# A change to a kernel

A Trainium2 kernel in raw Bass. Each change is traced through the code before it is run; then its result is given, and at the end why.

## The inputs

From the reference program:

~~~python
D_MODEL = 1024
BATCH = 1
SEQ = 1024
DEPTH = 1
CHUNK = 64
Q_BLOCK = 128
EPS = 1e-6
MIX_WIDTH = D_MODEL
SB_HEAD_DIM = 64
SB_HEADS = (MIX_WIDTH // 2) // SB_HEAD_DIM
SB_WIDTH = SB_HEADS * SB_HEAD_DIM
MLA_V = 64
MLA_HEADS = (MIX_WIDTH - SB_WIDTH) // MLA_V
MLA_WIDTH = MLA_HEADS * MLA_V
MLA_NOPE = 64
MLA_ROPE = 32
MLA_Q_RANK = 384
MLA_KV_RANK = 256
ROPE_THETA = 10000.0
IN_SPLITS = (SB_WIDTH, SB_WIDTH, SB_WIDTH, MLA_Q_RANK, MLA_KV_RANK, MLA_ROPE)
IN_WIDTH = sum(IN_SPLITS)
MEM_TOKENS = 256
MEM_HEADS = 4
MEM_HEAD_DIM = D_MODEL // MEM_HEADS
N_GROUPS = 4
EXPERTS_PER_GROUP = 4
N_EXPERTS = N_GROUPS * EXPERTS_PER_GROUP
EXPERT_TOP_K = 2
EXPERT_FF = 512
kernel_name = "hybrid_stickbreak_mla_mem_hmoe_layer"
~~~

The reference program's inputs, by name, type and shape:

~~~text
x: float32 [1, 1024, 1024]
mem: float32 [1, 256, 1024]
positions: int32 [1, 1024]
norm_mix_g: float32 [1024]
w_in: float32 [1024, 2208]
mla_q_norm_g: float32 [384]
w_uq: float32 [384, 768]
mla_kv_norm_g: float32 [256]
w_ukv: float32 [256, 1024]
mla_qn_g: float32 [64]
mla_qr_g: float32 [32]
mla_kn_g: float32 [64]
mla_kr_g: float32 [32]
sb_out_g: float32 [512]
mla_out_g: float32 [512]
w_o: float32 [1024, 1024]
norm_mem_g: float32 [1024]
mem_src_g: float32 [1024]
w_mq: float32 [1024, 1024]
w_mkv: float32 [1024, 2048]
mem_qhead_g: float32 [256]
mem_khead_g: float32 [256]
w_mo: float32 [1024, 1024]
norm_moe_g: float32 [1024]
w_group: float32 [1024, 4]
b_group: float32 [4]
w_router: float32 [1024, 16]
b_router: float32 [16]
w_gate: float32 [16, 1024, 512]
w_up: float32 [16, 1024, 512]
w_down: float32 [16, 512, 1024]
~~~

## The kernel

This version passes the check below. Parts that the changes do not touch are left out, as marked.

~~~python
import math
import numpy as np
import concourse.bass as bass
from concourse import mybir
from contextlib import ExitStack
F32 = mybir.dt.float32
F32R = mybir.dt.float32r
BF16 = mybir.dt.bfloat16
I32 = mybir.dt.int32
ACT = mybir.ActivationFunctionType
ALU = mybir.AluOpType
AX = mybir.AxisListType
P = 128
SEQ, DM, MEM = 1024, 1024, 256
T, DC, MT = SEQ // P, DM // P, MEM // P
# ... lines 16 to 22 left out
SBW = HEADS * HD
# ... lines 24 to 28 left out
NE, FF = NG * EG, 512
FC = FF // P
GRP = 4
UNITS = {"sb": [(p, g) for g in (1, 0) for p in range(PAIRS)], "mla": [(p, g) for g in (0, 1) for p in range(PAIRS)]}
N_UNITS = 2 * PAIRS
ROWS = 2 * GRP
TAIL = 32
STRIPS = P // TAIL
# ... lines 37 to 43 stand in the diff
PARTS = 4
BIG = 64.0
class Steps:
    def __init__(self, eng, own):
        self.eng, self.own, self.counts, self.last = eng, own, {}, None
    def __call__(self, ins, sem=None):
        sem = self.own if sem is None else sem
        self.counts[sem.name] = self.counts.get(sem.name, 0) + 1
        ins.then_inc(sem, 1)
        self.last = (sem, self.counts[sem.name])
# ... lines 54 to 75 stand in the diff
    return GRP * (UNITS[kind][u][1] + 1)
GROUPS = (("w_v", 2 * SBW, SBW), ("w_q", 0, SBW), ("w_k", SBW, SBW), ("w_cq", MLA0, QR), ("w_ckv", MLA0 + QR, KVR + ROPE),
# ... lines 78 to 110 left out
    def add(kind, key, engine, n=2):
# ... lines 112 to 162 left out
def moe_layer(nc, x, mem, positions, norm_mix_g, w_in, mla_q_norm_g, w_uq, mla_kv_norm_g, w_ukv,
# ... lines 164 to 178 left out
    tn_dram = nc.dram_tensor("tn_rows", [SEQ, DM], F32).ap()
    ctx = ExitStack()
    with ctx:
# ... lines 182 to 188 left out
        def over(name, dt, at, *dims):
            assert at + math.prod(dims) <= ARENA
            return nc.alloc_sbuf_tensor_at(name, [P, *dims], dt, offset=base + 4 * at)
        psum = ctx.enter_context(nc.psum_tensor("psum", [P, 8, 512], F32))
        def cut(at, *dims):
            n = math.prod(dims)
            assert at + n <= ARENA
            v = arena[:, at:at + n]
            if len(dims) == 2:
                v = v.rearrange("p (a b) -> p a b", a=dims[0])
            elif len(dims) == 3:
                v = v.rearrange("p (a b c) -> p a b c", a=dims[0], b=dims[1])
            return v
# ... lines 202 to 257 left out
        p_short, at = {}, 44288
# ... lines 259 to 290 left out
        stage = (over("gate_stage", F32, 24576, DC, FF), over("up_stage", F32, 36864, DC, FF),
# ... lines 292 to 306 left out
        place = cut(41312, T, NE)
# ... lines 308 to 314 left out
        above = cut(42384, NE, T - 1)
# ... lines 316 to 319 left out
        ident = small("ident", [P, P])
        before = small("before", [P, P])
# ... lines 322 to 326 left out
        lane = rtmp[:, 2, :]
# ... lines 328 to 367 left out
        STRIP = 32
# ... lines 369 to 374 left out
        extra = cut(48768, NE)
# ... lines 376 to 381 left out
        adrf = cut(49824, 4, 2 * T)
        tokf = small("tokf", [P, T])
        tok1 = small("tok1", [P, T])
        thr = small("thr", [P, T - 1])
        nums = small("nums", [P, 2 * NE], I32)
# ... lines 387 to 393 stand in the diff
        table_t = cut(9404, 3 * NT)
        pads_t = cut(9452, NT)
# ... lines 396 to 402 stand in the diff
        differs = cut(9888, SLOTS - 1)[0:1, :]
# ... lines 404 to 414 stand in the diff
        pad_row = small("pad_row", [P, 1])
        tiny = singles[:, 3:4]
# ... lines 417 to 433 left out
        s_te = {"act": sem("transposition_bank_emptied_by_act"), "dve": sem("transposition_bank_emptied_by_dve")}
# ... lines 435 to 509 left out
        s_tab = sem("table_product")
        s_lane = sem("table_numbers_made")
        s_ab = sem("token_marks_ready")
        s_idx = sem("token_table_ready")
# ... lines 514 to 518 left out
        s_go = sem("gather_allowed")
        s_ic = sem("slot_indices_ready")
        s_xg = sem("slot_rows_gathered")
        s_xt = sem("slot_rows_transposed")
        s_xh = sem("slot_rows_high_ready")
        s_xl = sem("slot_rows_rest_ready")
        s_gf = sem("gate_product")
        s_ua = sem("up_product")
        s_xgt = sem("tail_rows_gathered")
        s_si = sem("silu_ready")
        s_h = sem("expert_hidden_ready")
        s_ht = sem("expert_hidden_transposed")
        s_hth = sem("expert_hidden_high_ready")
        s_htl = sem("expert_hidden_rest_ready")
        s_y = sem("down_product")
        s_yo = sem("down_copied")
        s_ys = sem("sums_begun")
        s_ya = sem("expert_rows_added")
# ... lines 537 to 543 left out
        def bank(i):
            return psum[:, i, :]
# ... lines 546 to 563 left out
        def _(sp):
# ... lines 565 to 663 left out
            for j in range(T):
# ... lines 665 to 669 left out
                sp.dma_start(tn_dram[rows(ORDER[j]), :], tn).then_inc(s_tnd, 16)
# ... lines 671 to 675 left out
            n_slots = sp.value_load(ends_i[0:1, NE - 1:NE], min_val=NE, max_val=SLOTS - 1)
# ... lines 677 to 679 left out
            def next_weights_behind_tail(part, rests_done, tail_made, e, new):
                if part == 1:
                    sp.wait_ge(s_ua, tail_made)
                sp.wait_ge(s_lo[part], rests_done)
                if part != 1:
                    sp.wait_ge((s_gf, s_ua, s_y)[part], tail_made)
# ... lines 686 to 693 left out
            def loads(slot, tail, tail_next):
                e, new = plan(slot.at(1, 0, 1))
                if tail:
                    next_weights_behind_tail(2, slot.at(2, 0, 2), slot.at(2, 1, 1), e, new)
                else:
# ... lines 699 to 705 stand in the diff
                    for part in range(2):
# ... lines 707 to 719 stand in the diff
        @block.gpsimd
        def _(pool):
# ... lines 722 to 808 left out
            def pick(column, n):
                pool.tensor_copy(idx[:, 0:n], idx_all[:, column, 0:n].rearrange("p a b -> p (a b)")).then_inc(s_ic, 1)
# ... lines 811 to 827 stand in the diff
            do(pool.tensor_tensor(is_home, slotf[0:1, 0:NE].unsqueeze(2).to_broadcast([1, NE, NE]),
                                  home[0:1, :].unsqueeze(1).to_broadcast([1, NE, NE]), ALU.subtract))
            do(pool.tensor_tensor(is_over, slotf[0:1, NE:SLOTS].unsqueeze(2).to_broadcast([1, SLOTS - NE, NE]),
                                  ends[0:1, :].unsqueeze(1).to_broadcast([1, SLOTS - NE, NE]), ALU.subtract))
# ... lines 832 to 850 left out
            do.settle()
            do(pool.tensor_scalar(newt[0:1, 1:SLOTS], differs, 0.0, 1.0, ALU.is_equal, ALU.is_lt), s_plan)
            pool.wait_ge(s_idx, 1)
            pool.wait_ge(s_xt, 2)
# ... lines 855 to 893 stand in the diff
            with nc.allow_non_contiguous_dma(reason="small gain vectors laid along the partitions"):
                act.dma_start(gx[:, :], norm_mix_g.rearrange("(c p) -> p c", p=P)).then_inc(s_gx, 16)
                act.dma_start(gmem[:, :], mem_src_g.rearrange("(c p) -> p c", p=P)).then_inc(s_gcol, 16)
            def empty(key, dst, src):
# ... lines 898 to 948 left out
            def down_turned(kind, i):
                j = ROUND[(kind, i, 0)]
                act.wait_ge(s_t, j + 1)
                first, n = (0, 3) if kind == "cq" else (3, 2)
# ... lines 953 to 1286 left out
            def rows_high(slot):
                for half in range(2):
                    act.wait_ge(s_xt, slot.at(2, 1, 1 + half))
                    act.activation(xT[0][:, 4 * half:4 * half + 4, :].rearrange("p a b -> p (a b)"), bank(half),
                                   ACT.Copy).then_inc(s_xh, 1)
# ... lines 1292 to 1296 left out
            n_slots = act.value_load(ends_i[0:1, NE - 1:NE], min_val=NE, max_val=SLOTS - 1)
            def plain_slot(slot, then):
                act.wait_ge(s_gf, slot.at(1, 1, 1))
                act.activation(hrow, bank(2), ACT.Silu).then_inc(s_si, 1)
                high(slot, 2)
                for half in range(2):
                    act.wait_ge(s_ht, slot.at(2, 0, 1 + half))
                    act.activation(hTe[0][:, 2 * half:2 * half + 2, :].rearrange("p a b -> p (a b)"),
                                   bank(5 - 2 * half)[:, 0:2 * P], ACT.Copy).then_inc(s_hth, 1)
                    if half == 0:
                        rows_high(then)
                high(then, 0)
                high(then, 1, (0,))
                act.wait_ge(s_yf, slot.at(1, 0, 1))
                for half in range(2):
                    act.wait_ge(s_y, slot.at(2, 1, 1 + half))
# ... lines 1313 to 1335 stand in the diff
                    act.wait_ge(s_y, slot.at(2, 1, 2 + half))
# ... lines 1337 to 1349 stand in the diff
            def one(ins, sem_=None):
                do(ins, sem_)
                do.settle()
# ... lines 1353 to 1378 left out
            def rstds(pair_, n=None):
                dve.wait_ge(s_sq, 2 * pair_ + 2 if n is None else n + 1)
# ... lines 1381 to 1383 left out
            def input_rest(key, split_, halves_=range(2)):
                for half in halves_:
                    i = ROUND[(*key, half)]
                    v = (slice(None), slice(4 * half, 4 * half + 4), slice(key[1] * P, (key[1] + 1) * P))
                    dve.wait_ge(s_hh, 2 * key[1] + half + 1 + (2 * T if key[0] == "mem" else 0))
# ... lines 1389 to 1614 left out
            def rest(slot, part, steps):
                n = (DC if part < 2 else FC) // PARTS
                for c in steps:
                    k = slice(n * c, n * c + n)
                    dve.wait_ge(s_hi[part], slot.at(PARTS, 0, c + 1))
                    ins = dve.tensor_tensor(split[part][1][:, k, :], stage[part][:, k, :],
                                            split[part][0][:, k, :].bitcast(F32), ALU.subtract)
                    if c % 2:
                        ins.then_inc(s_lo[part], 1)
# ... lines 1624 to 1745 left out
            def over(v, n):
                return v.unsqueeze(2).to_broadcast([P, v.shape[-1], n])
            def along(v, n):
                return v.unsqueeze(1).to_broadcast([P, n, v.shape[-1]])
# ... lines 1750 to 1861 left out
            ranks = bank(j % 2)[:, 0:T * NE].rearrange("p (t e) -> p t e", t=T)
            total = bank(j % 2)[:, T * NE:(T + 1) * NE]
            for v in (slice(0, T // 2), slice(T // 2, T)):
                do(dve.tensor_tensor(first_onehot[:, v, :], lane.unsqueeze(1).to_broadcast([P, T // 2, P]),
                                     ranks[:, v, 0:1].to_broadcast([P, T // 2, P]), ALU.is_equal), s_ab)
# ... lines 1867 to 1889 stand in the diff
            one(dve.tensor_tensor(place, place, beyond, ALU.add))
            dve.wait_ge(s_first, 1)
            do(dve.tensor_scalar(idx[:, 0:1], bank(4)[:, 0:1], -1.0, 0.0, ALU.add, ALU.max), s_idx0)
# ... lines 1893 to 1916 left out
            def rows_rest(slot):
                for half in range(2):
                    v = slice(4 * half, 4 * half + 4)
                    dve.wait_ge(s_xh, slot.at(2, 1, 1 + half))
                    dve.tensor_tensor(xT[1][:, v, :], bank(half).rearrange("p (a b) -> p a b", a=4),
                                      xT[0][:, v, :].bitcast(F32), ALU.subtract).then_inc(s_xl, 1)
            rows_rest(FIRST)
            dve.wait_ge(s_tab, 1)
            found = bank(6)[:, 0:TAB]
            do(dve.tensor_scalar(idx_all[:, :, 0], found, -1.0, 0.0, ALU.add, ALU.max))
            pads = above.rearrange("p a b -> p (a b)")[:, 0:SLOTS]
            one(dve.tensor_scalar(pads, found[:, 0:SLOTS], 0.0, pad_row[:, 0:1], ALU.is_equal, ALU.mult))
# ... lines 1929 to 1934 stand in the diff
                v = slice(c * T, c * T + T)
# ... lines 1936 to 1959 stand in the diff
                    if half == 0:
                        dve.wait_ge(s_si, slot.at(1, 1, 1))
                    dve.wait_ge(s_ua, slot.at(2, 0, 1 + half))
                    dve.scalar_tensor_tensor(out=hrow[:, cols], in0=hrow[:, cols], scalar=share[:, bass.ds(slot.at(1, 0, 0), 1)],
                                             in1=bank(3 + half)[:, 0:256], op0=ALU.mult, op1=ALU.mult).then_inc(s_h, 1)
                for half in range(2):
                    v = slice(2 * half, 2 * half + 2)
                    dve.wait_ge(s_hth, slot.at(2, 0, 1 + half))
                    dve.tensor_tensor(hTe[1][:, v, :], bank(5 - 2 * half)[:, 0:2 * P].rearrange("p (a b) -> p a b", a=2),
                                      hTe[0][:, v, :].bitcast(F32), ALU.subtract).then_inc(s_htl, 1)
# ... lines 1970 to 1983 stand in the diff
                rows_rest(then)
                dve.wait_ge(s_hth, slot.at(2, 0, 2))
                dve.tensor_tensor(hTe[1][:, :, :], bank(5).rearrange("p (a b) -> p a b", a=FC),
                                  hTe[0][:, :, :].bitcast(F32), ALU.subtract).then_inc(s_htl, 1)
# ... lines 1988 to 2001 stand in the diff
                i = ROUND[key]
                if i >= 2:
                    engine, count = EMPTIED[i - 2]
                    pe.wait_ge(s_te[engine], count)
                return bank(i % 2)
            def turn(key, blocks):
                dst = begin(key)
                at = 0
                for src in blocks:
                    rows = src.shape[-1]
                    mm = pe.transpose(dst[0:rows, at:at + P], src, ident[:, :])
                    at += P
                mm.then_inc(s_t, 1)
            def product(dst, pairs_, sem_=None):
                n = len(pairs_)
                for i, (a, b) in enumerate(pairs_):
                    mm = pe.matmul(dst, a, b, start=(i == 0), stop=(i == n - 1))
                if sem_ is not None:
                    mm.then_inc(sem_, 1)
# ... lines 2021 to 2024 left out
            def split_product(dst, n, lhs, rhs, sem_=None, ks=None, ready=None):
                for k in (range(n) if ks is None else ks):
                    if ready is not None:
                        pe.wait_ge(s_wl, ready + k + 1)
                    for i, (a, b) in enumerate(((0, 0), (0, 1), (1, 0))):
                        mm = pe.matmul(dst, lhs(a, k), rhs(b, k), start=(k == 0 and i == 0), stop=(k == n - 1 and i == 2))
                if sem_ is not None:
                    mm.then_inc(sem_, 1)
# ... lines 2033 to 2081 left out
            for p in range(PAIRS):
                mm = pe.transpose(dst[:, p * T:(p + 1) * T], v_last[:, p * P:(p + 1) * P], ident[0:T, 0:T])
# ... lines 2084 to 2286 left out
            def route_in_strips(j):
                dst = begin(("router", j, 0))
                for half in range(2):
                    pe.wait_ge(s_te["act"], EMPTIED[ROUND[("tT", j, half)]][1])
                    for i in range(P // STRIP):
                        k = 4 * half + i
                        at = (NG + NE) * k
                        mm = pe.matmul(dst[STRIP * i:STRIP * i + STRIP, 0:P], wr_all[:, at:at + STRIP], tT[:, k, :],
# ... lines 2295 to 2369 left out
            for t in range(T):
                mm = pe.matmul(dst[:, (t + 1) * NE:(T + 1) * NE].rearrange("p (t e) -> p t e", e=NE), ones_r,
                               marks[:, t, :].unsqueeze(1).to_broadcast([P, T - t, NE]), start=False, stop=(t == T - 1))
            mm.then_inc(s_t, 1)
            for t in range(T):
                if t % (T // 2) == 0:
                    pe.wait_ge(s_ab, t // (T // 2) + 1)
                mm = pe.matmul(bank(4)[:, 0:2], first_onehot[:, t, :], first_token[:, t, :], start=(t == 0), stop=(t == T - 1))
            mm.then_inc(s_first, 1)
            def table(cs):
                for c in cs:
                    if c % (T // 2) == 0:
                        pe.wait_ge(s_ab, 2 + c // (T // 2) + 1)
                    mm = pe.matmul(bank(6)[:, 0:3 * TAB], onehot[:, c, :], table_at[:, c, :, :].rearrange("p a s -> p (a s)"),
                                   start=(c == 0), stop=(c == 2 * T - 1))
                return mm
            def rows_in(slot):
                pe.wait_ge(s_xg, slot.at(16, 0, 16))
                for half in range(2):
                    for c in range(4):
                        at = (4 * half + c) * P
                        mm = pe.transpose(bank(half)[:, c * P:(c + 1) * P], xg[:, at:at + P], ident[:, :])
# ... lines 2392 to 2418 stand in the diff
            def plain_slot(slot, then, between=None):
                pe.wait_ge(s_xl, slot.at(2, 0, 2))
                for part in range(2):
# ... lines 2422 to 2429 stand in the diff
                        if half == 0:
# ... lines 2431 to 2436 stand in the diff
                        at = (2 * half + c) * P
                        mm = pe.transpose(bank(5 - 2 * half)[:, c * P:(c + 1) * P], hrow[:, at:at + P], ident[:, :])
                    mm.then_inc(s_ht, 1)
                    if half == 0:
                        rows_in(then)
                for part in range(2):
                    pe.wait_ge(s_htl, slot.at(2, -1, part + 1))
                    weights(slot, 2, part)
                    for half in range(2):
                        split_product(bank(6 + half), FC, lambda a, k: hTe[a][:, k, :],
                                      lambda b, k: split[2][b][:, k, 512 * half:512 * half + 512],
                                      s_y if part else None, range(2 * part, 2 * part + 2))
            def tail_slot(slot, then):
                pe.wait_ge(s_xl, slot.at(2, 0, 2))
                weights(slot, 0, 0)
# ... lines 2452 to 2473 stand in the diff
                    mm = pe.transpose(bank(5)[:, c * P:(c + 1) * P], hrow[:, c * P:(c + 1) * P], ident[:, :])
# ... lines 2475 to 2481 stand in the diff
                    for half in range(2):
                        split_product(bank(6 + half), FC, lambda a, k: hTe[a][:, k, :],
                                      lambda b, k: split[2][b][:, k, 512 * half:512 * half + 512],
                                      s_y if part else None, range(2 * part, 2 * part + 2))
# ... lines 2486 to 2498 stand in the diff
        "mla_qn_g", "mla_qr_g", "mla_kn_g", "mla_kr_g", "sb_out_g", "mla_out_g", "w_o", "norm_mem_g",
        "mem_src_g", "w_mq", "w_mkv", "mem_qhead_g", "mem_khead_g", "w_mo", "norm_moe_g", "w_group",
# ... lines 2501 to 2516 left out
~~~

## The check

Each version is built for the chip and then run in the instruction-level simulator with its race detector on. The run must end, and the outputs must be finite and agree with the reference within bounds. A version can fail by a data race, a semaphore race, a deadlock, NaN or inf, wrong values, a read of memory that it has not written, or a refusal by the build. The simulator fills memory that was never written with NaN and refuses most reads of bytes that still belong to an earlier tile. The race detector takes semaphore waits and drains, with what follows from them, as order. Queue order serves between TensorE's matmuls and transposes, except in the row-tile case below; on another engine it does not order a compute instruction's write after an earlier compute instruction's read, whatever the distance. It also counts as data races, when nothing orders them, two engines on one PSUM bank and 32-partition quadrant, reads included; two matmuls from different row tiles of one tiling mode into one bank and quadrant; and two Pool instructions in which different Q7 cores both read or both write the same 16 partitions, the cores being counted from each operand's start partition. A wait on an engine's compute instruction covers its earlier compute instructions. Most reads of SBUF or PSUM bytes last written under another tensor's name are refused, padding included.

## Change 1, to the kernel above

~~~diff
--- before.py
+++ after.py
@@ -37,7 +37,7 @@
 PIECE = DM // STRIPS
 SLOTS = (2 * SEQ) // P + NE
 WITH_TAIL = NE // 2
-NT = NE
+NT = 12
 TAIL_CODES = 4096
 TURNS = 6
 TAB = SLOTS + 2
@@ -54,22 +54,26 @@
     def settle(self):
         self.eng.wait_ge(*self.last)
 class Slot:
-    def __init__(self, first, tails, i=None, step=0, tail_step=0):
-        self.of = first, tails, i, step, tail_step
+    def __init__(self, first, with_tail, i=None, step=0, tail_step=0, tails=0, tail_at=0):
+        self.of = first, with_tail, i, step, tail_step
+        self.tails, self.tail_at = tails, tail_at
     def at(self, per_slot, per_tail, more):
-        first, tails, i, step, tail_step = self.of
+        first, with_tail, i, step, tail_step = self.of
         k = per_slot * step + per_tail * tail_step
-        c = per_slot * first + per_tail * tails + more
+        c = per_slot * first + per_tail * with_tail + more
         return k * i + c if k else c
-    def after(self, tail):
-        first, tails, *loop = self.of
-        return Slot(first + 1, tails + tail, *loop)
-FIRST, SECOND = Slot(0, 0), Slot(1, 0)
-EVEN_LAST = Slot(2 * TURNS + 2, WITH_TAIL - 1)
-def even(i):
-    return Slot(2, 1, i, 2, 1)
+    def after(self):
+        first, with_tail, *loop = self.of
+        return Slot(first + 1, with_tail + (self.tails > 0), *loop)
+FIRST = Slot(0, 0)
+SECOND = Slot(1, 0, tails=3, tail_at=0)
+THIRD = Slot(2, 1, tails=2, tail_at=3)
+MORE_TAILS = 3
+EVEN_LAST = Slot(2 * TURNS + 2, WITH_TAIL - 1, tails=1, tail_at=5 + TURNS - 1)
 def odd(i):
     return Slot(3, 2, i, 2, 1)
+def even(i):
+    return Slot(4, 2, i, 2, 1, tails=1, tail_at=i + 5)
 def plain(s):
     return Slot(0, WITH_TAIL, s, 1)
 def blocks(kind, u):
@@ -387,7 +391,8 @@
         eidt = small("eidt", [P, SLOTS], I32)
         newt = small("newt", [P, SLOTS], I32)
         ends_i = small("ends_i", [P, NE], I32)
-        idx_all = over("idx_all", I32, 9216, TAB, 4)
+        idx_all = over("idx_all", I32, 9216, TAB, 2)
+        idx_tail = over("idx_tail", I32, 9488, NT, 2)
         idx = small("idx", [P, 4], I32)
         share = cut(9352, TAB)
         share_t = cut(9388, NT)
@@ -396,7 +401,7 @@
         piece_t = cut(9468, NT)
         hit_t = cut(14144, 2 * T, NT)
         table_at_t = over("tail_table_at", F32R, 14400, 2 * T, 3, NT)
-        order, room_t, head_at, tail_at, key, room, home = (cut(48640 + NE * i, NE) for i in range(7))
+        order, room_t, head_at, tail_at, key, room, home, few = (cut(48640 + NE * i, NE) for i in range(8))
         is_home = cut(12864, NE, NE)[0:1, :, :]
         is_over = cut(9600, SLOTS - NE, NE)[0:1, :, :]
         expert_of = cut(9856, SLOTS)[0:1, :]
@@ -404,11 +409,12 @@
         in_use = cut(9920, SLOTS - 1)[0:1, :]
         expert_no = small("expert_no", [P, NE])
         order_bias = small("order_bias", [P, NE])
-        ysb_t = cut(9600, PIECE)
-        h_t = cut(9856, P)
-        hT_t = cut(9984, P)
-        xg_t = cut(12864, PIECE)
-        xT_t = cut(13120, 2 * P)
+        MOST = SECOND.tails
+        ysb_t = cut(9600, MOST, PIECE)
+        h_t = cut(10368, MOST, P)
+        hT_t = cut(10752, MOST, P)
+        xg_t = cut(11136, MOST, PIECE)
+        xT_t = cut(11904, MOST, 2 * P)
         onehot_t = over("tail_onehot", F32R, 13632, 2 * T, TAIL)
         strip = small("strip", [P, 1])
         strip_i = small("strip_i", [P, 1], I32)
@@ -699,7 +705,7 @@
                     next_weights(2, slot.at(2, 0, 2), e, new)
                 e, new = plan(slot.at(1, 0, 2))
                 if tail_next:
-                    then = slot.after(tail)
+                    then = slot.after()
                     next_weights_behind_tail(0, slot.at(2, 0, 4), then.at(1, 1, 2), e, new)
                     next_weights_behind_tail(1, slot.at(2, 0, 4), then.at(2, 0, 1), e, new)
                 else:
@@ -707,13 +713,15 @@
                         next_weights(part, slot.at(2, 0, 4), e, new)
             loads(FIRST, False, True)
             loads(SECOND, True, True)
-            with sp.Fori(0, TURNS) as i:
+            loads(THIRD, True, False)
+            with sp.Fori(0, TURNS - 1) as i:
+                loads(odd(i), False, True)
                 loads(even(i), True, False)
-                loads(odd(i), False, True)
+            loads(odd(TURNS - 1), False, True)
             sp.wait_ge(s_y, EVEN_LAST.at(2, 1, 1))
             with sp.Fori(2 * TURNS + 2, last) as s:
                 loads(plain(s), False, False)
-            all_added = sp.snap(16 * n_slots + 16 * WITH_TAIL)
+            all_added = sp.snap(16 * n_slots + 16 * (WITH_TAIL + MORE_TAILS))
             sp.wait_ge(s_ya, all_added)
             sp.sem_inc(s_end, 1)
             sp.wait_ge(s_ys, FIRST_ROWS)
@@ -811,17 +819,17 @@
             def fetch(token):
                 pool.indirect_dma_start(out=xg, out_offset=None, in_=tn_dram,
                                         in_offset=bass.IndirectOffsetOnAxis(ap=token, axis=0)).then_inc(s_xg, 16)
-            def fetch_tail(piece):
-                pool.indirect_dma_start(out=xg_t, out_offset=None, in_=tn_dram.rearrange("s (i n) -> (s i) n", i=STRIPS),
+            def fetch_tail(t, piece):
+                pool.indirect_dma_start(out=xg_t[:, t, :], out_offset=None, in_=tn_dram.rearrange("s (i n) -> (s i) n", i=STRIPS),
                                         in_offset=bass.IndirectOffsetOnAxis(ap=piece, axis=0)).then_inc(s_xgt, 16)
             def add_rows():
                 pool.indirect_dma_start(out=out2, out_offset=bass.IndirectOffsetOnAxis(ap=idx[:, 1:2], axis=0),
                                         in_=ysb, in_offset=None, bounds_check=SEQ - 1, oob_is_err=False,
                                         compute_op=ALU.add).then_inc(s_ya, 16)
-            def add_tail():
+            def add_tail(t, piece):
                 pool.indirect_dma_start(out=out2.rearrange("s (i n) -> (s i) n", i=STRIPS),
-                                        out_offset=bass.IndirectOffsetOnAxis(ap=idx[:, 3:4], axis=0),
-                                        in_=ysb_t, in_offset=None, bounds_check=STRIPS * SEQ - 1, oob_is_err=False,
+                                        out_offset=bass.IndirectOffsetOnAxis(ap=piece, axis=0),
+                                        in_=ysb_t[:, t, :], in_offset=None, bounds_check=STRIPS * SEQ - 1, oob_is_err=False,
                                         compute_op=ALU.add).then_inc(s_ya, 16)
             fetch(idx[:, 0:1])
             pool.wait_ge(s_ends, 1)
@@ -855,39 +863,63 @@
             fetch(idx[:, 2:3])
             n_slots = pool.value_load(ends_i[0:1, NE - 1:NE], min_val=NE, max_val=SLOTS - 1)
             pool.sem_inc(s_yf, 1)
-            def move_rows(slot, tail, tail_next):
+            def begin_rows(slot, picks):
                 column = pool.snap(slot.at(1, 0, 2))
-                pool.wait_ge(s_xt, slot.at(2, 1, 4 + tail))
-                pick(bass.ds(column, 1), 4 if tail or tail_next else 2)
-                pool.wait_ge(s_ic, slot.at(1, 0, 1))
+                pool.wait_ge(s_xt, slot.at(2, 1, 4 + (slot.tails > 0)))
+                pick(bass.ds(column, 1), 2)
+                pool.wait_ge(s_ic, picks)
                 pool.sem_inc(s_go, 1)
                 fetch(idx[:, 0:1])
-                if tail_next:
-                    fetch_tail(idx[:, 2:3])
-                if tail:
-                    pool.wait_ge(s_yo, slot.at(2, 1, 1))
-                    pool.sem_inc(s_go, 1)
-                    add_tail()
-                pool.wait_ge(s_yo, slot.at(2, 1, 2 + tail))
+            def end_rows(slot, added):
+                pool.wait_ge(s_yo, slot.at(2, 1, 2 + (slot.tails > 0)))
                 pool.sem_inc(s_go, 1)
                 add_rows()
-                pool.wait_ge(s_ya, slot.at(16, 16, 16 + 16 * tail))
+                pool.wait_ge(s_ya, added)
                 pool.sem_inc(s_yf, 1)
-            pool.wait_ge(s_idx, 2)
-            move_rows(FIRST, False, True)
-            move_rows(SECOND, True, True)
+            def pick_tail(which, use):
+                pool.tensor_copy(idx[:, 2 + use:3 + use], idx_tail[:, bass.ds(which, 1), use]).then_inc(s_ic, 1)
+            begin_rows(FIRST, 1)
+            for t in range(SECOND.tails):
+                fetch_tail(t, idx_tail[:, SECOND.tail_at + t, 0:1])
+            end_rows(FIRST, 16)
+            begin_rows(SECOND, 2)
+            for t in range(THIRD.tails):
+                fetch_tail(t, idx_tail[:, THIRD.tail_at + t, 0:1])
+            pool.wait_ge(s_yo, SECOND.at(2, 1, 1))
+            for t in range(SECOND.tails):
+                add_tail(t, idx_tail[:, SECOND.tail_at + t, 1:2])
+            end_rows(SECOND, 16 * 5)
+            begin_rows(THIRD, 3)
+            pool.wait_ge(s_yo, THIRD.at(2, 1, 1))
+            for t in range(THIRD.tails):
+                add_tail(t, idx_tail[:, THIRD.tail_at + t, 1:2])
+            end_rows(THIRD, 16 * 8)
             with pool.Fori(0, TURNS) as i:
-                move_rows(even(i), True, False)
-                move_rows(odd(i), False, True)
-            move_rows(EVEN_LAST, True, False)
+                slot = odd(i)
+                which = pool.snap(i + 5)
+                pool.wait_ge(s_xt, slot.at(2, 1, 4))
+                pick_tail(which, 0)
+                begin_rows(slot, slot.at(2, 0, -1))
+                fetch_tail(0, idx[:, 2:3])
+                end_rows(slot, slot.at(16, 16, 16 + 16 * MORE_TAILS))
+                slot = even(i)
+                which = pool.snap(i + 5)
+                pool.wait_ge(s_xt, slot.at(2, 1, 5))
+                pick_tail(which, 1)
+                begin_rows(slot, slot.at(2, 0, -1))
+                pool.wait_ge(s_yo, slot.at(2, 1, 1))
+                pool.sem_inc(s_go, 1)
+                add_tail(0, idx[:, 3:4])
+                end_rows(slot, slot.at(16, 16, 32 + 16 * MORE_TAILS))
             with pool.Fori(2 * TURNS + 3, n_slots) as s:
-                move_rows(plain(s), False, False)
+                begin_rows(plain(s), s + 13)
+                end_rows(plain(s), plain(s).at(16, 16, 16 + 16 * MORE_TAILS))
             all_fetched = pool.snap(16 * n_slots + 32)
             all_split = pool.snap(2 * n_slots + 2)
             for part in range(2):
                 pool.wait_ge(s_lo[part], all_split)
             pool.wait_ge(s_xg, all_fetched)
-            pool.wait_ge(s_xgt, 16 * WITH_TAIL)
+            pool.wait_ge(s_xgt, 16 * (WITH_TAIL + MORE_TAILS))
         @block.scalar
         def _(act):
             do = Steps(act, s_act)
@@ -1313,23 +1345,31 @@
                     act.activation(ysb[:, 512 * half:512 * half + 512], bank(6 + half), ACT.Copy).then_inc(s_yo, 1)
                 high(then, 1, (1, 2, 3))
             def tail_slot(slot, then):
+                n = slot.tails
                 act.wait_ge(s_xt, slot.at(2, 1, 3))
-                act.activation(xT_t, bank(4)[:, 2 * P:4 * P], ACT.Copy).then_inc(s_xh, 1)
+                copied_out = act.activation(xT_t[:, 0, :], bank(4)[:, 2 * P:4 * P], ACT.Copy)
+                if n > 1:
+                    copied_out = act.activation(xT_t[:, 1:n, :].rearrange("p a b -> p (a b)"), bank(6)[:, 0:2 * P * (n - 1)], ACT.Copy)
+                copied_out.then_inc(s_xh, 1)
                 act.wait_ge(s_gf, slot.at(1, 1, 1))
                 act.activation(hrow, bank(2), ACT.Silu).then_inc(s_si, 1)
                 high(slot, 2, (0, 1))
                 act.wait_ge(s_gf, slot.at(1, 1, 2))
-                act.activation(h_t, bank(4)[:, 0:P], ACT.Silu).then_inc(s_si, 1)
+                act.activation(h_t[:, 0:n, :].rearrange("p a b -> p (a b)"), bank(4)[:, 0:n * P], ACT.Silu).then_inc(s_si, 1)
                 high(slot, 2, (2, 3))
                 act.wait_ge(s_ht, slot.at(2, 0, 1))
-                act.activation(hT_t, bank(2)[:, 0:P], ACT.Copy).then_inc(s_hth, 1)
+                act.activation(hT_t[:, 0:n, :].rearrange("p a b -> p (a b)"), bank(2)[:, 0:n * P], ACT.Copy).then_inc(s_hth, 1)
                 rows_high(then)
                 act.wait_ge(s_ht, slot.at(2, 0, 2))
                 act.activation(hTe[0][:, :, :].rearrange("p a b -> p (a b)"), bank(5), ACT.Copy).then_inc(s_hth, 1)
                 high(then, 0, (0, 1))
                 act.wait_ge(s_yf, slot.at(1, 0, 1))
                 act.wait_ge(s_y, slot.at(2, 1, 1))
-                act.activation(ysb_t, bank(3)[:, 0:PIECE], ACT.Copy).then_inc(s_yo, 1)
+                m = min(n, 2)
+                copied_out = act.activation(ysb_t[:, 0:m, :].rearrange("p a b -> p (a b)"), bank(3)[:, 0:m * PIECE], ACT.Copy)
+                if n > 2:
+                    copied_out = act.activation(ysb_t[:, 2, :], bank(4)[:, 0:PIECE], ACT.Copy)
+                copied_out.then_inc(s_yo, 1)
                 high(then, 0, (2, 3))
                 high(then, 1, (0,))
                 for half in range(2):
@@ -1337,13 +1377,13 @@
                     act.activation(ysb[:, 512 * half:512 * half + 512], bank(6 + half), ACT.Copy).then_inc(s_yo, 1)
                 high(then, 1, (1, 2, 3))
             plain_slot(FIRST, SECOND)
-            tail_slot(SECOND, SECOND.after(True))
+            tail_slot(SECOND, THIRD)
+            tail_slot(THIRD, THIRD.after())
             with act.Fori(0, TURNS) as i:
-                tail_slot(even(i), odd(i))
-                plain_slot(odd(i), odd(i).after(False))
-            tail_slot(EVEN_LAST, EVEN_LAST.after(True))
+                plain_slot(odd(i), even(i))
+                tail_slot(even(i), even(i).after())
             with act.Fori(2 * TURNS + 3, n_slots) as s:
-                plain_slot(plain(s), plain(s).after(False))
+                plain_slot(plain(s), plain(s).after())
         @block.vector
         def _(dve):
             do = Steps(dve, s_dve)
@@ -1867,23 +1907,29 @@
             one(dve.scalar_tensor_tensor(out=key, in0=total, scalar=float(NE), in1=order_bias[:, :], op0=ALU.mult, op1=ALU.add))
             one(dve.tensor_tensor(greater, along(key, NE), key.unsqueeze(2).to_broadcast([P, NE, NE]), ALU.is_gt))
             one(dve.tensor_reduce(order, greater, AX.X, ALU.add))
-            do(dve.tensor_scalar(room_t, order, float(WITH_TAIL), float(TAIL), ALU.is_lt, ALU.mult))
+            do(dve.tensor_scalar(room_t, order, float(WITH_TAIL), None, ALU.is_lt))
+            do(dve.tensor_scalar(few, order, 1.0, None, ALU.is_lt))
             do(dve.tensor_scalar(tail_at, order, float(WITH_TAIL), -float(NE - 3), ALU.is_ge, ALU.mult))
             one(dve.tensor_scalar(home, order, 2.0, 1.0, ALU.mult, ALU.max))
-            do(dve.tensor_tensor(key, total, room_t, ALU.subtract))
-            do(dve.tensor_scalar(room, room_t, float(P), None, ALU.add))
+            do(dve.scalar_tensor_tensor(out=room, in0=order, scalar=2.0, in1=few, op0=ALU.is_lt, op1=ALU.add))
             one(dve.tensor_tensor(home, home, tail_at, ALU.add))
+            do(dve.tensor_tensor(few, few, room, ALU.add))
+            do(dve.tensor_tensor(room_t, room_t, room, ALU.add))
             one(dve.memset(home[:, 0:1], 0.0))
+            do(dve.tensor_tensor(few, order, few, ALU.subtract))
+            do(dve.tensor_scalar(head_at, home, -float(P), float(TAIL_CODES - P + 3 * TAIL), ALU.mult, ALU.add))
+            do(dve.tensor_scalar(room, room_t, float(TAIL), float(P), ALU.mult, ALU.add))
+            one(dve.scalar_tensor_tensor(out=key, in0=room_t, scalar=-float(TAIL), in1=total, op0=ALU.mult, op1=ALU.add))
+            do(dve.scalar_tensor_tensor(out=head_at, in0=few, scalar=float(TAIL), in1=head_at, op0=ALU.mult, op1=ALU.add))
+            one(dve.tensor_tensor(above, key.unsqueeze(2).to_broadcast([P, NE, T - 1]), along(thr[:, :], NE), ALU.is_gt))
             do(dve.tensor_tensor(beyond, ranks, along(room, T), ALU.is_ge))
-            do(dve.tensor_scalar(head_at, home, -float(P - TAIL), float(TAIL_CODES - P), ALU.mult, ALU.add))
-            one(dve.tensor_tensor(above, key.unsqueeze(2).to_broadcast([P, NE, T - 1]), along(thr[:, :], NE), ALU.is_gt))
+            do(dve.scalar_tensor_tensor(out=tail_at, in0=home, scalar=float(P), in1=head_at, op0=ALU.mult, op1=ALU.add))
+            one(dve.tensor_reduce(extra, above, AX.X, ALU.add))
             do(dve.scalar_tensor_tensor(out=place, in0=ranks, scalar=float(P), in1=along(head_at, T), op0=ALU.is_ge, op1=ALU.mult))
-            do(dve.tensor_scalar(room, room_t, float(TAIL_CODES), None, ALU.add))
-            one(dve.tensor_reduce(extra, above, AX.X, ALU.add))
-            do(dve.tensor_tensor(place, place, ranks, ALU.add), s_te["dve"])
-            do(dve.scalar_tensor_tensor(out=tail_at, in0=home, scalar=float(TAIL), in1=room, op0=ALU.mult, op1=ALU.add))
+            do(dve.tensor_tensor(tail_at, tail_at, room, ALU.add))
             one(dve.tensor_tensor_scan(ends, ones[:, 0:NE], extra, float(NE), ALU.mult, ALU.add))
             do(dve.tensor_copy(ends_i[:, :], ends), s_ends)
+            do(dve.tensor_tensor(place, place, ranks, ALU.add), s_te["dve"])
             one(dve.scalar_tensor_tensor(out=tail_at, in0=ends_0[:, 0:NE], scalar=float(P), in1=tail_at, op0=ALU.mult, op1=ALU.subtract))
             do(dve.scalar_tensor_tensor(out=place, in0=along(home, T), scalar=float(P), in1=place, op0=ALU.mult, op1=ALU.add))
             one(dve.tensor_tensor(beyond, beyond, along(tail_at, T), ALU.mult))
@@ -1929,6 +1975,10 @@
             do(dve.tensor_scalar(idx[:, 2:3], found[:, 1:2], -1.0, 0.0, ALU.add, ALU.max))
             one(dve.scalar_tensor_tensor(out=idx_all[:, 2:TAB, 1], in0=found[:, 0:SLOTS], scalar=-1.0, in1=pads,
                                          op0=ALU.add, op1=ALU.add), s_idx)
+            rest(FIRST, 1, (0, 1))
+            one(dve.tensor_copy(share, bank(6)[:, TAB:2 * TAB]))
+            one(dve.tensor_tensor(share, share, bank(6)[:, 2 * TAB:3 * TAB], ALU.add))
+            rest(FIRST, 1, (2, 3))
             one(dve.tensor_tensor(hit_t, slot_t.unsqueeze(1).to_broadcast([P, 2 * T, NT]),
                                   adrf[:, 3, :].unsqueeze(2).to_broadcast([P, 2 * T, NT]), ALU.is_equal))
             for c in range(2):
@@ -1936,24 +1986,21 @@
                 do(dve.tensor_tensor(table_at_t[:, v, 0, :], hit_t[:, v, :], tok1[:, :].unsqueeze(2).to_broadcast([P, T, NT]), ALU.mult))
             for i, factor in ((1, share_high.bitcast(F32)), (2, share_rest)):
                 do(dve.tensor_tensor(table_at_t[:, :, i, :], hit_t, factor.unsqueeze(2).to_broadcast([P, 2 * T, NT]), ALU.mult))
-            do(dve.tensor_tensor(onehot_t[:, :, :], lane[:, 0:TAIL].unsqueeze(1).to_broadcast([P, 2 * T, TAIL]),
-                                 adrf[:, 2, :].unsqueeze(2).to_broadcast([P, 2 * T, TAIL]), ALU.is_equal), s_ab)
-            rest(FIRST, 1, (0, 1))
-            one(dve.tensor_copy(share, bank(6)[:, TAB:2 * TAB]))
-            one(dve.tensor_tensor(share, share, bank(6)[:, 2 * TAB:3 * TAB], ALU.add))
-            rest(FIRST, 1, (2, 3))
-            dve.wait_ge(s_tab, 2)
-            for i in range(STRIPS):
-                do(dve.tensor_copy(table_t[TAIL * i:TAIL * i + TAIL, :], bank(7)[0:TAIL, 0:3 * NT]))
-            do.settle()
-            do(dve.tensor_scalar(pads_t, table_t[:, 0:NT], 0.0, float(STRIPS * SEQ + STRIPS), ALU.is_equal, ALU.mult))
-            do(dve.tensor_tensor(share_t, table_t[:, NT:2 * NT], table_t[:, 2 * NT:3 * NT], ALU.add))
-            one(dve.tensor_scalar(piece_t, table_t[:, 0:NT], float(STRIPS), -float(STRIPS), ALU.mult, ALU.add))
-            do(dve.scalar_tensor_tensor(out=idx_all[:, 2:2 + NT, 3], in0=piece_t, scalar=strip[:, 0:1], in1=pads_t,
-                                        op0=ALU.add, op1=ALU.add))
-            one(dve.tensor_scalar(idx_all[:, 1:1 + NT, 2], piece_t, 0.0, strip[:, 0:1], ALU.max, ALU.add), s_idx)
+            one(dve.tensor_tensor(onehot_t[:, :, :], lane[:, 0:TAIL].unsqueeze(1).to_broadcast([P, 2 * T, TAIL]),
+                                  adrf[:, 2, :].unsqueeze(2).to_broadcast([P, 2 * T, TAIL]), ALU.is_equal), s_ab)
+            def tail_places():
+                dve.wait_ge(s_tab, 2)
+                for i in range(STRIPS):
+                    do(dve.tensor_copy(table_t[TAIL * i:TAIL * i + TAIL, :], bank(2)[0:TAIL, 0:3 * NT]))
+                do.settle()
+                do(dve.tensor_scalar(pads_t, table_t[:, 0:NT], 0.0, float(STRIPS * SEQ + STRIPS), ALU.is_equal, ALU.mult))
+                do(dve.tensor_tensor(share_t, table_t[:, NT:2 * NT], table_t[:, 2 * NT:3 * NT], ALU.add))
+                one(dve.tensor_scalar(piece_t, table_t[:, 0:NT], float(STRIPS), -float(STRIPS), ALU.mult, ALU.add))
+                do(dve.scalar_tensor_tensor(out=idx_tail[:, :, 1], in0=piece_t, scalar=strip[:, 0:1], in1=pads_t,
+                                            op0=ALU.add, op1=ALU.add))
+                one(dve.tensor_scalar(idx_tail[:, :, 0], piece_t, 0.0, strip[:, 0:1], ALU.max, ALU.add), s_idx)
             n_slots = dve.value_load(ends_i[0:1, NE - 1:NE], min_val=NE, max_val=SLOTS - 1)
-            def plain_slot(slot, then):
+            def plain_slot(slot, then, between=None):
                 for half in range(2):
                     cols = slice(256 * half, 256 * half + 256)
                     rest(slot, 2, (1, 2) if half else (0,))
@@ -1970,14 +2017,18 @@
                     if half == 0:
                         rows_rest(then)
                 rest(slot, 2, (3,))
+                if between is not None:
+                    between()
                 rest(then, 0, range(PARTS))
                 rest(then, 1, range(PARTS))
             def tail_slot(slot, then):
                 rest(slot, 2, (0, 1, 2))
                 dve.wait_ge(s_si, slot.at(1, 1, 2))
                 dve.wait_ge(s_ua, slot.at(2, 0, 1))
-                dve.scalar_tensor_tensor(out=h_t, in0=h_t, scalar=share_t[:, bass.ds(slot.at(1, 0, 0), 1)], in1=bank(5)[:, 0:P],
-                                         op0=ALU.mult, op1=ALU.mult).then_inc(s_h, 1)
+                for t in range(slot.tails):
+                    scaled = dve.scalar_tensor_tensor(out=h_t[:, t, :], in0=h_t[:, t, :], scalar=share_t[:, bass.ds(slot.tail_at + t, 1)],
+                                                      in1=bank(5)[:, t * P:(t + 1) * P], op0=ALU.mult, op1=ALU.mult)
+                scaled.then_inc(s_h, 1)
                 dve.wait_ge(s_ua, slot.at(2, 0, 2))
                 dve.scalar_tensor_tensor(out=hrow, in0=hrow, scalar=share[:, bass.ds(slot.at(1, 0, 0), 1)],
                                          in1=bank(3), op0=ALU.mult, op1=ALU.mult).then_inc(s_h, 1)
@@ -1988,14 +2039,14 @@
                 rest(slot, 2, (3,))
                 rest(then, 0, range(PARTS))
                 rest(then, 1, range(PARTS))
-            plain_slot(FIRST, SECOND)
-            tail_slot(SECOND, SECOND.after(True))
+            plain_slot(FIRST, SECOND, tail_places)
+            tail_slot(SECOND, THIRD)
+            tail_slot(THIRD, THIRD.after())
             with dve.Fori(0, TURNS) as i:
-                tail_slot(even(i), odd(i))
-                plain_slot(odd(i), odd(i).after(False))
-            tail_slot(EVEN_LAST, EVEN_LAST.after(True))
+                plain_slot(odd(i), even(i))
+                tail_slot(even(i), even(i).after())
             with dve.Fori(2 * TURNS + 3, n_slots) as s:
-                plain_slot(plain(s), plain(s).after(False))
+                plain_slot(plain(s), plain(s).after())
         @block.tensor
         def _(pe):
             def begin(key):
@@ -2392,27 +2443,31 @@
                     mm.then_inc(s_xt, 1)
             def weights(slot, part, half):
                 pe.wait_ge(s_lo[part], slot.at(2, 0, half + 1))
-            def tail_rows_by(part, dst):
-                for k in range(DC):
-                    at = P * (k % 2) + TAIL * (k // 2)
-                    for i in range(STRIPS):
-                        mm = pe.matmul(dst[TAIL * i:TAIL * i + TAIL, 0:P], xT_t[:, at:at + TAIL],
-                                       stage[part][:, k, P * i:P * i + P], start=(k == 0), stop=(k == DC - 1))
+            def tail_rows_by(part, dst, n):
+                for t in range(n):
+                    for k in range(DC):
+                        at = P * (k % 2) + TAIL * (k // 2)
+                        for i in range(STRIPS):
+                            mm = pe.matmul(dst[TAIL * i:TAIL * i + TAIL, t * P:(t + 1) * P], xT_t[:, t, at:at + TAIL],
+                                           stage[part][:, k, P * i:P * i + P], start=(k == 0), stop=(k == DC - 1))
                 return mm
-            def tail_down():
-                for k in range(FC):
-                    for i in range(STRIPS):
-                        mm = pe.matmul(bank(3)[TAIL * i:TAIL * i + TAIL, 0:PIECE], hT_t[:, TAIL * k:TAIL * k + TAIL],
-                                       stage[2][:, k, PIECE * i:PIECE * i + PIECE], start=(k == 0), stop=(k == FC - 1))
+            def tail_down(n):
+                for t in range(n):
+                    dst = bank(3 + t // 2)[:, PIECE * (t % 2):PIECE * (t % 2) + PIECE]
+                    for k in range(FC):
+                        for i in range(STRIPS):
+                            mm = pe.matmul(dst[TAIL * i:TAIL * i + TAIL, :], hT_t[:, t, TAIL * k:TAIL * k + TAIL],
+                                           stage[2][:, k, PIECE * i:PIECE * i + PIECE], start=(k == 0), stop=(k == FC - 1))
                 return mm
             pe.wait_ge(s_te["dve"], EMPTIED[ROUND[("rank", 0, 0)]][1])
             table(range(T // 2))
             rows_in(FIRST)
             table(range(T // 2, 2 * T)).then_inc(s_tab, 1)
             def tail_table():
+                pe.wait_ge(s_si, 1)
                 pe.wait_ge(s_ab, 7)
                 for c in range(2 * T):
-                    mm = pe.matmul(bank(7)[0:TAIL, 0:3 * NT], onehot_t[:, c, :], table_at_t[:, c, :, :].rearrange("p a s -> p (a s)"),
+                    mm = pe.matmul(bank(2)[0:TAIL, 0:3 * NT], onehot_t[:, c, :], table_at_t[:, c, :, :].rearrange("p a s -> p (a s)"),
                                    start=(c == 0), stop=(c == 2 * T - 1))
                 mm.then_inc(s_tab, 1)
             rows = lambda a, k: xT[a][:, k, :]
@@ -2422,8 +2477,6 @@
                     weights(slot, 0, part)
                     split_product(bank(2), DC, rows, lambda b, k: split[0][b][:, k, :], s_gf if part else None,
                                   range(4 * part, 4 * part + 4))
-                if between is not None:
-                    between()
                 for half in range(2):
                     cols = slice(256 * half, 256 * half + 256)
                     for part in range(2):
@@ -2431,6 +2484,8 @@
                             weights(slot, 1, part)
                         split_product(bank(3 + half)[:, 0:256], DC, rows, lambda b, k: split[1][b][:, k, cols],
                                       s_ua if part else None, range(4 * part, 4 * part + 4))
+                if between is not None:
+                    between()
                 for half in range(2):
                     pe.wait_ge(s_h, slot.at(2, 0, 1 + half))
                     for c in range(2):
@@ -2452,22 +2507,29 @@
                 split_product(bank(2), DC, rows, lambda b, k: split[0][b][:, k, :], None, range(0, 4))
                 weights(slot, 0, 1)
                 split_product(bank(2), DC, rows, lambda b, k: split[0][b][:, k, :], None, range(4, 6))
-                pe.wait_ge(s_xgt, slot.at(0, 16, 16))
-                for c in range(2):
-                    mm = pe.transpose(bank(4)[:, (2 + c) * P:(3 + c) * P], xg_t[:, c * P:(c + 1) * P], ident[:, :])
+                n = slot.tails
+                pe.wait_ge(s_xgt, 16 * n if slot is SECOND else slot.at(0, 16, 16 * MORE_TAILS + 16))
+                if n > 1:
+                    pe.wait_ge(s_yo, slot.at(2, 1, 0))
+                for t in range(n):
+                    for c in range(2):
+                        dst = bank(4)[:, (2 + c) * P:(3 + c) * P] if t == 0 else bank(6)[:, (2 * t - 2 + c) * P:(2 * t - 1 + c) * P]
+                        mm = pe.transpose(dst, xg_t[:, t, c * P:(c + 1) * P], ident[:, :])
                 mm.then_inc(s_xt, 1)
                 split_product(bank(2), DC, rows, lambda b, k: split[0][b][:, k, :], s_gf, range(6, 8))
                 pe.wait_ge(s_xh, slot.at(2, 1, 3))
                 pe.wait_ge(s_st[0], slot.at(16, 0, 16))
-                tail_rows_by(0, bank(4)).then_inc(s_gf, 1)
+                tail_rows_by(0, bank(4), n).then_inc(s_gf, 1)
                 pe.wait_ge(s_st[1], slot.at(16, 0, 16))
-                tail_rows_by(1, bank(5)).then_inc(s_ua, 1)
+                tail_rows_by(1, bank(5), n).then_inc(s_ua, 1)
                 for part in range(2):
                     weights(slot, 1, part)
                     split_product(bank(3), DC, rows, lambda b, k: split[1][b][:, k, :], s_ua if part else None,
                                   range(4 * part, 4 * part + 4))
                 pe.wait_ge(s_h, slot.at(2, 0, 1))
-                pe.transpose(bank(2)[:, 0:P], h_t, ident[:, :]).then_inc(s_ht, 1)
+                for t in range(n):
+                    mm = pe.transpose(bank(2)[:, t * P:(t + 1) * P], h_t[:, t, :], ident[:, :])
+                mm.then_inc(s_ht, 1)
                 rows_in(then)
                 pe.wait_ge(s_h, slot.at(2, 0, 2))
                 for c in range(FC):
@@ -2475,7 +2537,7 @@
                 mm.then_inc(s_ht, 1)
                 pe.wait_ge(s_hth, slot.at(2, 0, 1))
                 pe.wait_ge(s_st[2], slot.at(16, 0, 16))
-                tail_down().then_inc(s_y, 1)
+                tail_down(n).then_inc(s_y, 1)
                 pe.wait_ge(s_htl, slot.at(2, -1, 1))
                 for part in range(2):
                     weights(slot, 2, part)
@@ -2486,13 +2548,14 @@
             pe.wait_ge(s_ends, 1)
             n_slots = pe.value_load(ends_i[0:1, NE - 1:NE], min_val=NE, max_val=SLOTS - 1)
             plain_slot(FIRST, SECOND, tail_table)
-            tail_slot(SECOND, SECOND.after(True))
+            pe.wait_ge(s_idx, 2)
+            tail_slot(SECOND, THIRD)
+            tail_slot(THIRD, THIRD.after())
             with pe.Fori(0, TURNS) as i:
-                tail_slot(even(i), odd(i))
-                plain_slot(odd(i), odd(i).after(False))
-            tail_slot(EVEN_LAST, EVEN_LAST.after(True))
+                plain_slot(odd(i), even(i))
+                tail_slot(even(i), even(i).after())
             with pe.Fori(2 * TURNS + 3, n_slots) as s:
-                plain_slot(plain(s), plain(s).after(False))
+                plain_slot(plain(s), plain(s).after())
 def prod_count(kind, u):
     return sum(2 * blocks(kind, v) for v in range(u + 1))
 _INS = ["x", "mem", "positions", "norm_mix_g", "w_in", "mla_q_norm_g", "w_uq", "mla_kv_norm_g", "w_ukv",
~~~

### Trace

1. The diff, hunk by hunk.
- NT goes 16 → 12. `Slot` gains `tails`/`tail_at`. SECOND has 3 tails, THIRD has 2, and later tail slots have 1.
- `idx_all` shrinks to TAB x 2. A new `idx_tail` (I32, words 9488, NT x 2) holds tail fetch and add indices.
- `few` is added. The tail buffers `ysb_t`, `h_t`, `hT_t`, `xg_t`, `xT_t` triple and move.
- SP: slot order becomes FIRST, SECOND, THIRD, then odd/even. The `s_ya` total changes.
- Pool: `fetch_tail` and `add_tail` take an index operand. `move_rows` splits into `begin_rows` and `end_rows`, with `pick_tail` added. `s_ic`, `s_ya`, `s_xgt` counts change, and `pool.wait_ge(s_idx, 2)` goes away.
- ACT: multi-tail copies from banks 4, 6, 2, 3.
- DVE: routing arithmetic is changed. The tail table is read from bank 2 in `tail_places`, now called inside `plain_slot(FIRST)`.
- PE: `tail_table` writes bank 2 after up. Tail loops run over t, and `pe.wait_ge(s_idx, 2)` comes after FIRST.

2. Space of the moved buffers. `ysb_t` is 9600 + 3*256 = 10368, `h_t` ends at 10752, `hT_t` at 11136, `xg_t` at 11904, `xT_t` at 12672. The next printed user, `is_home`, starts at 12864. `idx_tail` takes 9488..9512; `piece_t` ends at 9468 + 12 = 9480 and `is_over` starts at 9600. No overlap among these.

3. Slot counts. Does `s_xgt` fit? SECOND waits 48 = 3 fetches. THIRD waits at(0,16,64) = 16 + 64 = 80 = 5 fetches. even(0) has with_tail 2, so 32 + 64 = 96 = 6. THIRD's fetches are issued only after `s_xt` reaches SECOND.at(2,1,5) = 7, which comes after SECOND's tail transposes, so 48 is met only by SECOND's three. The counts agree.

4. `s_ic`. FIRST, SECOND and THIRD use 1, 2, 3. odd(0) picks twice and waits at(2,0,-1) = 5; even(0) waits 7; even(5) is slot 14, waiting 27. The first plain slot, s = 15, waits 28 = 27 + 1. All agree.

5. `s_ya`. FIRST 16. SECOND adds 3 tails and 1 row: 80. THIRD adds 2 and 1: 128. odd(0) waits 48 + 32 + 16 + 48 = 144 = 128 + 16. even(0) waits 64 + 32 + 32 + 48 = 176 = 144 + 32. Final total is 16 * n_slots + 16 * 11; tails are 3 + 2 + 6 = 11, and WITH_TAIL + MORE_TAILS = 8 + 3 = 11. Good.

6. PSUM for three tails. Bank 4 columns 256..511 take tail 0's transposes, bank 6 takes tails 1 and 2, 4 * 128 = 512 columns. Bank 6 is emptied by the previous slot's down copies, covered by `pe.wait_ge(s_yo, slot.at(2, 1, 0))`: for SECOND 2, for THIRD 4 + 1 = 5, matching 2 then 3 increments. Down products of tails go to bank 3 (0, 1) and bank 4 (2). Closed.

7. Bank 2 for the table. `tail_table` waits `s_si` 1, so ACT has finished the Silu read of bank 2. DVE reads it after `s_tab` 2. The next bank 2 writer is PE in SECOND, after `pe.wait_ge(s_idx, 2)`. That covers DVE's reads, since `tail_places` ends in the `s_idx` increment. Closed.

8. Now `idx_tail`: who writes it, and what does Pool wait for before reading it? The writers are both DVE, in `tail_places`:
`do(dve.scalar_tensor_tensor(out=idx_tail[:, :, 1], ...` and `one(dve.tensor_scalar(idx_tail[:, :, 0], ...), s_idx)`, the latter raising `s_idx` to 2. The first readers are on Pool, `fetch_tail(t, idx_tail[:, SECOND.tail_at + t, 0:1])` for t = 0, 1, 2, directly after `begin_rows(FIRST, 1)`.

9. Waits on that path. The old `pool.wait_ge(s_idx, 2)` stood before `move_rows(FIRST, ...)` and is removed. Pool keeps only `pool.wait_ge(s_idx, 1)`. `begin_rows(FIRST, 1)` waits `s_xt` >= 4 and `s_ic` >= 1; the latter is Pool's own pick. `pool.sem_inc(s_go, 1)` is an increment, not a wait. Could `s_xt` 4 imply the table indices?

10. `s_xt` 3 and 4 come from PE's `rows_in(SECOND)`, inside `plain_slot(FIRST)` right after the half-0 hidden transposes. Before it PE waits for `s_xg`, `s_lo`, `s_ab` 7 and `s_h` 1, none of which follows `tail_places`. PE's own wait on `s_idx` 2 stands after the whole of `plain_slot(FIRST)`. So `s_xt` 4 does not carry it.

11. The other direction: DVE in `plain_slot(FIRST)` scales both halves, takes the hidden rest of half 0, then runs `rows_rest(then)`, which waits for `s_xh` 3 and 4. ACT raises those in `rows_high` only after `s_xt` 3 and 4. Only after that, the half-1 rest (needing PE's second transposes and an ACT copy) and `rest(slot, 2, (3,))` does `between()` run, with four table copies and several settled steps. Thus the write of `idx_tail` necessarily follows `s_xt` 4 by a long chain, while Pool after `s_xt` 4 has just a small copy, one gather and then the tail gathers.

12. What do the gathers find? `idx_tail` is a new name from `over(...)` inside the arena, and its only printed writers are those two in `tail_places`. At the first `fetch_tail` no byte has been written under that name. The bytes are unwritten or belong to earlier arena data; as row indices into the 4096-row view they may also lie out of bounds, since `fetch_tail` sets no bounds check. The later DVE write is also unordered against the gather's index read, so a data race exists on the same bytes, but it can be recorded only once the write occurs.

13. Remaining uses. SECOND's `add_tail` comes after `s_yo` 3, which follows PE's wait on `s_idx` 2, so it is ordered. THIRD's fetches follow `s_xt` 7, likewise. Only the first three gathers are exposed.

14. Weighing. Counts, banks and space hold where printed. The dropped wait leaves Pool reading `idx_tail` before its first write, and that holds on practically every schedule. The forecast is a refused read of bytes not written under that name; the race on the same bytes is the second candidate, since it is the same missing order seen from the detector.

Verdict before the run: it reads memory that it has not written, or goes out of bounds (chance of passing: 4 in 100).

### Result

The version read memory that it had not written, or went out of bounds.

~~~text
RuntimeError: Attempt to read data for sbuf tensor idx_tail_112 (id: 122) accessed memory that's potentially conflicting with
  - arena (line 189, 
~~~

## Trying a fix

Step 9 found this fault. The message refuses a read of `idx_tail_112` because its bytes still count as `arena`'s, as they do before `tail_places` writes them. The three gathers after `begin_rows(FIRST, 1)` need `s_idx` at 2 first; the row pick needs only 1, so the wait goes between.

~~~diff
--- before.py
+++ after.py
@@ -880,4 +880,5 @@
                 pool.tensor_copy(idx[:, 2 + use:3 + use], idx_tail[:, bass.ds(which, 1), use]).then_inc(s_ic, 1)
             begin_rows(FIRST, 1)
+            pool.wait_ge(s_idx, 2)
             for t in range(SECOND.tails):
                 fetch_tail(t, idx_tail[:, SECOND.tail_at + t, 0:1])
~~~

The count 2 follows both writes of `idx_tail`, so the first gathers and all later readers on Pool are ordered. No cycle shows: `tail_places` needs `s_xt` 4, PE's table and the second row gather, all issued or reachable without Pool's later work. The new risk is a fault hidden until now, such as a left-out wait on `s_go`, which SECOND and THIRD no longer raise before `add_tail`. No such wait is printed, so passing is likely. Chance of passing: 83 in 100.

The patched version passed the check.

The run confirms that `pool.wait_ge(s_idx, 2)` after `begin_rows(FIRST, 1)` is enough for the check, with no deadlock; the patched version was not run on a chip. The patch cures the fault. The first three tail gathers need the indices that `tail_places` makes, so they could not rightly run beside it; the row gather stays ahead of the wait, and all that Pool does after the wait is held with them. The dropped `s_go` increments did no harm in this run, which does not show whether left-out lines use them.

## Why change 1 failed

What one engine writes may be read by another only behind a wait that follows, directly or through other waits, the last write of the bytes read. That order is needed under the stated check and on the chip alike; the refusal of bytes last written under another name belongs to the check alone. Before the change, `pool.wait_ge(s_idx, 2)` ahead of `move_rows(FIRST, False, True)` protected these reads.

A chip would be harmed too (not run). The Trainium skill's architecture page says the engines run in parallel and synchronize only through semaphores, so the gathers could take old bytes as row indices.

The trace in hindsight. The forecast was right. Steps 8 to 11 decided it, and they hold. Two side remarks are false, and neither bears on the verdict. Step 2 says there is no overlap among the ranges it lists, yet `is_over` takes words 9600 to 9855 and `ysb_t` starts at 9600; both are views of `arena` that already shared those words before the change. Step 1 says that all the tail buffers move, but `ysb_t` stays at 9600. The recounts agree: `s_xt` 7 before THIRD's fetches, `s_ic` 27 at even(5) and 28 at the first plain slot, `s_ya` 144 and 176, 11 tail additions, `xT_t` ending at 12672. Step 10's list of PE waits leaves out `s_si` 1 and `s_xl`, which do not follow `tail_places` either. Step 12's possible out-of-bounds index stays unsettled, and its race on the same bytes was not reported; the wait in the patched version orders that pair too.

To carry over. When a table's production is moved later and a wait on it is moved to another engine, check every engine that reads the table: each first read needs a wait that follows, directly or through other waits, the last write of the bytes it reads, and a semaphore that can be raised before that write cannot stand in.
